# Matrix product followed by a per-channel decaying recurrence over time

A Trainium2 kernel in Tile, and a series of changes to it. Each change is traced through the code, then its result is given.

The kernel walks pairs of 512-step chunks and, for each pair, eight groups of 128 output columns; the last two chunks go singly. GpSimd DMAs cast `x` to BF16 into `xb`, Vector transposes it in 32×32 blocks into `xw`, and copies split that into `xt`, from which (or, in the first steps, partly from `xw` itself) TensorE accumulates eight products per 512 columns into PSUM tiles named `ps0` to `ps2` or the two spare banks. An unpaired tile is scanned by Vector straight from PSUM. A paired one is copied and scaled by Scalar, joined by GpSimd, scanned over odd steps with the squared decay, and then filled at even steps. Vector transposes the results into `ot` for the stores, except that TensorE transposes those of the last four tiles, `pin` keeps each engine in the order of the code and the `agenda` strings, and the framework adds semaphores and hands slots from one tile of a name to the next.

## The reference

~~~python
import numpy as np
def setup_inputs():
    B, S, D = (16, 2048, 1024)
    return {'x': np.random.randn(B, S, D).astype(np.float32), 'w': np.random.randn(D, D).astype(np.float32), 'decay': (0.9 * np.random.rand(D) + 0.05).astype(np.float32)}
def reference(x, w, decay):
    B, S, D = x.shape
    xw = x @ w
    out = np.zeros_like(xw)
    out[:, 0, :] = xw[:, 0, :].copy()
    for t in range(1, S):
        out[:, t, :] = decay[None, :] * out[:, t - 1, :] + xw[:, t, :]
    return out.astype(np.float32)
import numpy as _np_drawn
_drawn = setup_inputs
def setup_inputs():
    _np_drawn.random.seed(47498954)
    return _drawn()
~~~

## The kernel

This version passes the check below.

~~~python
import dataclasses
from contextlib import ExitStack
import concourse.bass as bass
import concourse.tile as tile
from concourse import mybir
from concourse._compat import with_exitstack
from concourse.masks import make_identity
FP32 = mybir.dt.float32
BF16 = mybir.dt.bfloat16
ALU = mybir.AluOpType
def _ap(ap_obj: bass.AP, new_ap, extra_offset=0):
    return dataclasses.replace(
        ap_obj,
        ap=[list(p) for p in new_ap],
        offset=ap_obj.offset + extra_offset,
    )
@with_exitstack
def kernel_body(
    ctx: ExitStack,
    tc: tile.TileContext,
    x: bass.AP,
    w: bass.AP,
    decay: bass.AP,
    out: bass.AP,
):
    nc = tc.nc
    pin = tc.keep_in_program_order
    B, S, D = x.shape
    assert w.shape == (D, D)
    NQ = 4
    P = 32
    CQ = D // NQ
    K = CQ // P
    M = K // 2
    TL = 512
    NJ = TL // P
    NC = S // TL
    R = K // 2
    CH = D // 2
    CR = CH // NQ
    const = ctx.enter_context(tc.tile_pool(name="const", bufs=1))
    sb = ctx.enter_context(tc.tile_pool(name="sb", bufs=1))
    psp = ctx.enter_context(tc.tile_pool(name="psp", bufs=1, space=bass.MemoryType.PSUM))
    turns = {}
    def ring(pool, name, count, shape, dtype=FP32):
        i = turns[name] = turns.get(name, -1) + 1
        return pool.tile(shape, dtype, name=f"{name}{i % count}")
    def quad(q):
        return slice(q * P, (q + 1) * P)
    chunks = [(b, c * TL) for b in range(B) for c in range(NC)]
    nch = len(chunks)
    groups = [[c, c + 1] for c in range(0, nch, 2)]
    for g in groups:
        assert chunks[g[0]][0] == chunks[g[1]][0]
    dec = const.tile([128, K], FP32, name="dec")
    squares = [const.tile([128, K], FP32, name="squares")]
    wsb = const.tile([128, K, K, NQ, P], BF16, name="wsb")
    wcols = wsb.rearrange("p k (h r) q i -> p k h q r i", h=2)
    def ot_tile(nj):
        return ring(sb, "ot", 4, [128, nj, CR])
    xb_of = {}
    xw_of = {}
    xt_of = {}
    def load(c, q, j0=0, j1=NJ):
        b, t0 = chunks[c]
        if c not in xb_of:
            xb_of[c] = ring(sb, "xb", 3, [128, NJ, CQ], BF16)
        pin(nc.gpsimd.dma_start(
            out=xb_of[c][quad(q), j0:j1],
            in_=_ap(x, [[D, P], [P * D, j1 - j0], [1, CQ]],
                    (b * S + t0 + j0 * P) * D + q * CQ)))
    def turn(c, j0=0, j1=NJ, m0=0, m1=M):
        if c not in xw_of:
            xw_of[c] = ring(sb, "xw", 2, [128, M, NJ, P, 2], BF16)
        src = xb_of[c][:, j0:j1].rearrange("p j c -> p (j c)").bitcast(FP32)
        dst = xw_of[c].rearrange("p m j i e -> p (m j i e)").bitcast(FP32)
        pin(nc.vector.transpose(
            out=dst.rearrange("p (m j i) -> p j m i", m=M, i=P)[:, j0:j1, m0:m1],
            in_=src.rearrange("p (j m c) -> p j m c", m=M, c=P)[:, :, m0:m1]))
    def part(c, copy, m0, m1, j0=0, j1=NJ):
        if c not in xt_of:
            xt_of[c] = ring(sb, "xt", 5, [128, M, 2, TL], BF16)
        src = xw_of[c][:, m0:m1, j0:j1].rearrange("p m j i e -> p m e (j i)")
        pin(copy(out=xt_of[c][:, m0:m1, :, j0 * P:j1 * P], in_=src))
    def matmul(ps, n, k, xt, t0=0, t1=TL, start=0, pairs=None):
        if pairs is None:
            rhs = xt[:, k // 2, k % 2, t0:t1]
        else:
            rhs = pairs[:, k // 2, t0 // P:t1 // P, :, k % 2].rearrange("p j i -> p (j i)")
        lhs = wsb[:, k, n].rearrange("p q i -> p (q i)")
        return pin(nc.tensor.matmul(
            out=ps[:, t0 % ps.shape[1]:][:, 0:t1 - t0],
            lhsT=lhs,
            rhs=rhs,
            start=(k == 0 and t0 == start),
            stop=(k == K - 1),
        ))
    last = {}
    class Tile:
        def __init__(self, g, n, ps, outlets):
            self.b, self.t0 = chunks[g[0]]
            self.T = TL * len(g)
            self.n, self.ps, self.outlets = n, ps, outlets
            self.paired = n % R != R - 1
            if len(tiles) in flips or len(tiles) - len(slots) in flips:
                self.paired = not self.paired
            self.turn = len(tiles)
            self.lot = sum(t.paired for t in tiles)
            self.prev = None if self.t0 == 0 else last[n]
            if self.t0 + self.T < S:
                last[n] = const.tile([128, 1], FP32, name=f"keep{n}", bufs=2)
                self.keep = last[n]
            else:
                self.keep = None
        @property
        def so(self):
            if not hasattr(self, "held"):
                self.held = sb.tile([128, 2 * TL + 2], FP32, name=f"so{self.turn % 4}")
            return self.held
        def decayed(self, *srcs):
            h = ring(sb, "h", 4, [128, TL])[:, 0:self.T // 2]
            size = self.T // 2 // len(srcs)
            for i, src in enumerate(srcs):
                pin(nc.scalar.activation(
                    out=h[:, i * size:(i + 1) * size], in_=src,
                    func=mybir.ActivationFunctionType.Copy,
                    scale=dec[:, self.n:self.n + 1]))
            return h
        def parts(self):
            return self.ps if isinstance(self.ps, tuple) else (self.ps,)
        def pair(self):
            if self.paired:
                self.copy()
                self.odd()
                self.zero()
                self.join()
        def copy(self):
            self.xs = sb.tile([128, 2 * TL], FP32, name=f"xs{self.lot % 3}")[:, 0:self.T]
            size = self.T // len(self.parts())
            for i, ps in enumerate(self.parts()):
                pin(nc.scalar.copy(out=self.xs[:, i * size:(i + 1) * size], in_=ps))
        def odd(self):
            size = self.T // len(self.parts())
            self.g = self.decayed(*[ps[:, 0:size:2] for ps in self.parts()])
        def zero(self):
            if self.prev is None:
                pin(nc.gpsimd.memset(self.so[:, 1:2], 0.0))
            else:
                pin(nc.scalar.copy(out=self.so[:, 1:2], in_=self.prev))
        def join(self):
            odds = self.xs[:, 1:self.T:2]
            pin(nc.gpsimd.tensor_tensor(out=odds, in0=self.g, in1=odds, op=ALU.add))
        def scan(self):
            T, n, so = self.T, self.n, self.so
            if self.paired:
                pin(nc.vector.tensor_tensor_scan(
                    out=so[:, 3:T + 2:2],
                    data0=squares[-1][:, n:n + 1].to_broadcast([128, T // 2]),
                    data1=self.xs[:, 1:T:2],
                    initial=0.0 if self.prev is None else self.prev,
                    op0=ALU.mult,
                    op1=ALU.add,
                ))
            else:
                size = T // len(self.parts())
                for i, ps in enumerate(self.parts()):
                    self.run(ps, i * size, size)
        def run(self, ps, t, size):
            n, so = self.n, self.so
            if t:
                before = so[:, t + 1:t + 2]
            else:
                before = 0.0 if self.prev is None else self.prev
            return pin(nc.vector.tensor_tensor_scan(
                out=so[:, t + 2:t + 2 + size],
                data0=dec[:, n:n + 1].to_broadcast([128, size]),
                data1=ps,
                initial=before,
                op0=ALU.mult,
                op1=ALU.add,
            ))
        def scan_half(self, half):
            size = self.T // 2
            self.run(self.ps[half], half * size, size)
        def complete(self):
            if self.paired:
                self.even()
                self.fill()
            if self.keep is not None:
                self.save()
        def even(self):
            self.h = self.decayed(self.so[:, 1:self.T + 1:2])
        def late(self, half):
            size = self.T // 2
            t = half * size
            h = ring(sb, "h", 4, [128, TL])[:, 0:size // 2]
            pin(nc.scalar.activation(
                out=h, in_=self.so[:, t + 1:t + size + 1:2],
                func=mybir.ActivationFunctionType.Copy,
                scale=dec[:, self.n:self.n + 1]))
            pin(nc.gpsimd.tensor_tensor(
                out=self.so[:, t + 2:t + size + 2:2], in0=h,
                in1=self.xs[:, t:t + size:2], op=ALU.add))
        def fill(self):
            T = self.T
            pin(nc.gpsimd.tensor_tensor(
                out=self.so[:, 2:T + 2:2], in0=self.h, in1=self.xs[:, 0:T:2], op=ALU.add))
        def save(self):
            pin(nc.scalar.copy(out=self.keep, in_=self.so[:, self.T + 1:self.T + 2]))
        def back(self, half=None):
            n, c0 = self.n, self.n % R * P
            for outlet in self.outlets:
                if half not in (None, outlet.half):
                    continue
                t0, nj = outlet.t0, outlet.nj
                pin(nc.vector.transpose(
                    out=outlet.ot[:, :, c0:c0 + P],
                    in_=self.so[:, 2 + t0:2 + t0 + nj * P].rearrange(
                        "p (i t) -> p i t", t=P)))
                outlet.missing.remove(n)
                if not outlet.missing:
                    outlet.store(self.b, self.t0)
    class Outlet:
        def __init__(self, ns, nj, half=0, queues=(nc.sync,), pieces=1):
            self.pieces = pieces
            self.ns, self.missing, self.half = ns, set(ns), half
            self.nj, self.t0, self.queues = nj, half * nj * P, queues
            self.ot = ot_tile(nj)
        def store(self, b, t0):
            n0 = self.ns[0]
            c0 = n0 % R * P
            size = len(self.ns) * P
            nj = self.nj // self.pieces
            for j in range(0, self.nj, nj):
                for i, q in enumerate((0, 2, 1, 3)):
                    pin(self.queues[i % len(self.queues)].dma_start(
                        out=_ap(out, [[D, P], [P * D, nj], [1, size]],
                                (b * S + t0 + self.t0 + j * P) * D
                                + n0 // R * CH + q * CR + c0),
                        in_=self.ot[quad(q), j:j + nj, c0:c0 + size]))
    room = [ot_tile(2 * NJ).rearrange("p j c -> p (j c)") for _ in range(2)]
    size = M * CH
    stage = {(0, 0): room[0][:, 0:size],
             (0, 1): room[0][:, size:size * 3 // 2].bitcast(BF16),
             (1, 0): room[1][:, 0:size // 2].bitcast(BF16),
             (1, 1): room[1][:, size // 2:size].bitcast(BF16)}
    def load_w(queues, h, e):
        for i, q in enumerate((0, 2, 1, 3)):
            pin(queues[i % len(queues)].dma_start(
                out=stage[h, e][quad(q)].rearrange("p (m d) -> p m d", m=M),
                in_=_ap(w, [[2 * D, P], [2 * P * D, M], [1, CH]],
                        (q * CQ + e) * D + h * CH)))
    def settle(h, e, m, copy):
        src = stage[h, e][:, m * CH:(m + 1) * CH]
        pin(copy(out=wcols[:, 2 * m + e, h],
                 in_=src.rearrange("p (q r i) -> p q r i", q=NQ, r=R)))
    wide = const.tile([128, TL], FP32, name="wide")
    idle = wide[:, 0:TL // 2].bitcast(BF16)
    spare = ring(psp, "spare", 1, [128, TL])
    rows = const.tile([128, 2, P], FP32, name="rows")
    seed = const.tile([128, 128], FP32, name="seed")
    load_w((nc.sync, nc.scalar), 0, 0)
    pin(nc.vector.memset(wide, 0.0))
    pin(nc.vector.memset(seed, 0.0))
    pin(nc.scalar.copy(out=seed[:, 0:1], in_=wide[:, 0:1]))
    gate = const.tile([128, 128], BF16, name="gate")
    pin(nc.vector.memset(gate, 0.0))
    def spin(count, by, on):
        for _ in range(count):
            pin(nc.tensor.matmul(out=spare, lhsT=by, rhs=on, start=True, stop=True))
    spin(5, seed, wide)
    H = NJ // 2
    cuts = (((0, H + 2), (H + 2, NJ)), ((0, H), (H, NJ)))
    cols = const.tile([128, 2, P], FP32, name="cols")
    def load_half(i):
        for q in range(NQ):
            load(i // 2, q, *cuts[i // 2][i % 2])
    def spin_on(q):
        pin(nc.scalar.copy(out=gate[quad(q), 0:1], in_=xb_of[0][quad(q), 0, 0:1]))
        spin(1, gate, idle)
    def load_part(i):
        load_w((nc.gpsimd,), *((0, 1), (1, 0), (1, 1))[i])
    def part_one(i, copy):
        part(i // 8, copy, i % 4, i % 4 + 1, *cuts[i // 8][i // 4 % 2])
    def settle_one(i, copy):
        settle(i // 8, i // 4 % 2, i % 4, copy)
    def await_settled(i):
        mark = const.tile([128, 1], BF16, name=f"mark{i}")
        h, e, m = i // 8, i // 4 % 2, i % 4
        pin(nc.gpsimd.tensor_copy(out=mark, in_=wsb[:, 2 * m + e, h * R, 0, 0:1]))
    def load_decays(i):
        pin(nc.vector.memset(rows, 0.0))
        for q in range(NQ):
            pin(nc.sync.dma_start(
                out=rows[q * P:q * P + R],
                in_=_ap(decay, [[P, R], [CH, 2], [1, P]], q * CR)))
    def decays(i):
        pin(nc.vector.transpose(out=cols, in_=rows))
        pin(nc.vector.tensor_copy(
            out=dec.rearrange("p (h r) -> p h r", h=2), in_=cols[:, :, 0:R]))
        square(0)
    def square(i):
        pin(nc.vector.tensor_tensor(
            out=squares[-1][:, 0:K], in0=dec, in1=dec, op=ALU.mult))
    def square_again(i):
        squares.append(ring(psp, "spare1", 1, [128, TL]))
        pin(nc.scalar.copy(out=squares[1][:, 0:K], in_=squares[0]))
    ident = const.tile([128, 128], FP32, name="ident")
    def identity(i):
        pin(nc.gpsimd.memset(ident, 0.0))
        pin(nc.gpsimd.affine_select(
            out=ident, in_=ident, compare_op=ALU.not_equal, fill=1.0, base=0,
            pattern=[[-1, 128]], channel_multiplier=1))
    finals = ()
    def bank(name, count):
        return ring(psp, name, count, [128, R, 128])
    def cross(rs, some, where):
        for i in some:
            for r in rs:
                t = 2 + i * 128
                pin(nc.tensor.transpose(
                    out=where[i][:, r], in_=tiles[len(slots) - R + r].so[:, t:t + 128], identity=ident))
    def finale():
        six, six_late = ring(psp, "ps", 3, [128, TL]), ring(psp, "ps", 3, [128, TL])
        seven, seven_late = ring(psp, "spare", 1, [128, TL]), ring(psp, "ps", 3, [128, 2 * TL])
        return ((six[:, 0:TL // 2], six_late[:, TL // 2:TL]),
                (seven[:, 0:TL // 2], (seven_late[:, 0:TL // 4], seven_late[:, TL:TL * 5 // 4])))
    def half_of(n, half, ks=range(K)):
        ps = finals[n % R - 2][half]
        t = half * (TL // 2)
        for k in ks:
            matmul(ps, n, k, xt_of[nch - 1], t, t + TL // 2, t)
    def piece(t0, t1, ks):
        return [matmul(finals[1][1][t0 * 4 // TL - 2], K - 1, k, xt_of[nch - 1], t0, t1, t0)
                for k in ks]
    def scan_piece(t0, t1):
        return tiles[-1].run(finals[1][1][t0 * 4 // TL - 2], t0, t1 - t0)
    def ending(i):
        b, t0 = chunks[-1]
        wides = [ring(sb, *spot, [128, NQ, R, P])
                 for spot in (("xb", 3), ("xb", 3), ("xb", 3), ("h", 4))]
        def take(i, copy, src, r0=0, r1=R):
            pin(copy(out=wides[i].rearrange("p q r i -> p r q i")[:, r0:r1],
                     in_=src[i][:, r0:r1].rearrange("p r (q i) -> p r q i", q=NQ)))
        def leave(i):
            pin(nc.sync.dma_start(
                out=_ap(out, [[D, 128], [1, CH]], (b * S + t0 + i * 128) * D + CH),
                in_=wides[i].rearrange("p q r i -> p (q r i)")))
        act, dve = nc.scalar.copy, nc.vector.tensor_copy
        top = R - 1
        low = {0: bank("spare1", 1)}
        end = TL * 3 // 4
        cross((1,), (0,), low)
        piece(TL // 2, end, range(K))
        cross((2, 0), (0,), low)
        take(0, act, low, 0, top)
        piece(end, TL, range(0, 2))
        high = {0: bank("spare", 1)}
        cross((top,), (0,), high)
        take(0, act, high, top)
        leave(0)
        low[1] = bank("ps", 3)
        cross((1, 2, 0, top), (1,), low)
        take(1, act, low)
        leave(1)
        first = scan_piece(TL // 2, end)
        for late in piece(end, TL, range(2, K)):
            tc.declare_no_dep(late.ins, first.ins, reason="the two quarters stand in different banks")
        scan_piece(end, TL)
        low.update({2: bank("ps", 3), 3: bank("spare1", 1)})
        cross((1, 0, 2), (2,), low)
        high.update({2: bank("spare", 1), 3: bank("ps", 3)})
        cross((top,), (2,), high)
        cross((1, 0, 2), (3,), low)
        take(2, act, low, 0, top)
        take(2, act, high, top)
        leave(2)
        take(3, dve, low, 0, top)
        cross((top,), (3,), high)
        take(3, dve, high, top)
        leave(3)
    slots = [(g, n) for g in groups[:-1] for n in range(K)]
    slots += [([c], n) for c in groups[-1] for n in range(K)]
    tiles = []
    def turn_and_load(c):
        turn(c)
        if 2 <= c < nch - 3:
            loads.extend((c + 3, q) for q in range(NQ))
    loads = [(c, q) for c in (2, 3, 4) for q in range(NQ)]
    deeds = {
        "P": lambda s: tiles[s % len(slots)].pair(),
        "S": lambda s: tiles[s % len(slots)].scan(),
        "C": lambda s: tiles[s % len(slots)].complete(),
        "B": lambda s: tiles[s % len(slots)].back(),
        "T": turn_and_load,
        "X": lambda c: part(c, nc.scalar.copy, 0, 2),
        "Y": lambda c: part(c, nc.scalar.copy, 2, M),
        "x": lambda c: part(c, nc.vector.tensor_copy, 0, 2),
        "y": lambda c: part(c, nc.vector.tensor_copy, 2, M),
        "W": lambda i: settle_one(i, nc.vector.tensor_copy),
        "w": lambda i: settle_one(i, nc.scalar.copy),
        "M": load_half,
        "U": load_part,
        "r": await_settled,
        "E": lambda i: turn(i // 8, *cuts[i // 8][i // 4 % 2], i % 4, i % 4 + 1),
        "F": lambda i: part_one(i, nc.vector.tensor_copy),
        "G": lambda i: part_one(i, nc.scalar.copy),
        "K": spin_on,
        "R": load_decays,
        "D": decays,
        "d": square_again,
        "I": identity,
        "V": ending,
        "l": lambda s: tiles[s % len(slots)].late(0),
        "m": lambda s: tiles[s % len(slots)].late(1),
        "p": lambda s: tiles[s % len(slots)].copy(),
        "g": lambda s: tiles[s % len(slots)].odd(),
        "z": lambda s: tiles[s % len(slots)].zero(),
        "j": lambda s: tiles[s % len(slots)].join(),
        "a": lambda s: tiles[s % len(slots)].scan_half(0),
        "b": lambda s: tiles[s % len(slots)].scan_half(1),
        "h": lambda s: tiles[s % len(slots)].even(),
        "c": lambda s: tiles[s % len(slots)].fill(),
        "k": lambda s: tiles[s % len(slots)].save(),
        "A": lambda s: tiles[s % len(slots)].back(0),
        "Z": lambda s: tiles[s % len(slots)].back(1),
        "L": lambda i: load(*loads.pop(0)) if loads else None,
    }
    agenda = {
        -99: "M0 U0 M1 M2 M3 U1 U2 w0 W1 w2 W3 K3 E0 E1 G0 E2 G1 E3 F2 G3 W4 w5 W6 W7 E4 E5 G4 E6 G5 E7 F6 G7 R E8 E9 G8 E10 G9 E11 F10 G11 E12 L E13 G12 L E14 G13 E15 L F14 G15 D",
        0: "",
        1: "",
        2: "",
        3: "W8 S1 p0 L g0 w9 z0 W12 W13 r8 w10 w11 p2 W14 L W15 L r15 z2 g2 L j0 j2",
        4: "",
        5: "S3 d L S0 p4 h0 k3 L c0 S2 g4 B3 L",
        6: "T2 B1 k0 p5 L g5 j4 B0 T3 h2 L k1 X2 L c2 k2 Y2 j5 S4 z5",
        7: "L p6 g6 L z4 h4 L S7",
        8: "",
        9: "B2 X3 j6 Y3 c4 S5 z6 h5 p8 c5 L g8 k4 k7 L S6 h6",
        10: "k5 T4",
        11: "L p9 c6 g9 B4 T5 p10 z8 j8 g10 B5",
        12: "L S8 Y4 B7 h8 j9 S9 L z9 L c8 S11 L k6 h9 p12",
        13: "g12 B8 L c9 L",
        14: "j12 B9 X4 j10 S12 z12",
        15: "X5 S13 L B11 p14 L h12 B6 L Y5 g14",
        16: "z10 c12 S10 T6 h10 c10 j14 B10 S14 p16 p15 z14 g15 g16 h14 j15 c14 B12",
        17: "S15 B13 Y6 j16 L z15 S16",
        18: "z17 T7 h15 B14 c15 z18 p17 B15 g17",
        19: "z16 p18 g18 j18 Y7 L",
        20: "h16 j17 c16 L S18 h18 X6 L p20 k18 g20 S19 k16 c18 S17",
        21: "h17 B16",
        22: "T8 X7 c17 j20 k17 z20 B17 L S20 p21 L",
        23: "g21 B18 k20 p22 B19 z21 h20 k19 g22 j21 j22 S21 S23",
        24: "",
        25: "S22 c20 L z22 h21 c21 Y8 p24",
        26: "g24 h22 T9 L",
        27: "B20 p25 B21 c22 B23 z24 p26 L g26 k22 j24 g25 k23 j25 B22 j26 k21 S24 X8 S25 z26 S26 h24 z25 h25 S27",
        28: "Y9 c24 B24 c25 B27 h26 c26",
        29: "L p28 X9 L p29 g28 B26 j28",
        30: "T10 S28 g29 X10 p30 B25 L",
        31: "S31 B31 L",
        32: "z28 z29 L h28 j29 g30 L j30 L L c28 S30 S29 B28",
        33: "h29 L",
        34: "p32 g32 c29 z30",
        35: "p33 j32 h30 B29 c30 S32 g33 j33 L L z32 Y10 p34 g34 T11 h32 X11 j34 L z33 B30 S33 h33 c32",
        36: "z34 L S35 L k32 p36 S34 c33 h34 T12",
        37: "k34",
        38: "k35 g36 L B35 k33 p37 g37 j36 B32 c34 L Y11 j37 S36 B33 L",
        39: "S37",
        40: "T13 z36 p38 z37 B34 L Y12 g38 S39 k36 L L j38 h36 X12 c36 h37 c37 B36 Y13 p40 z38 S38 B37",
        41: "g40 p41 k39 B39 T14 z40 g41",
        42: "",
        43: "j40 k38",
        44: "h38 c38 p42 k37 S40 L g42 z41 j41 j42 X13 S41 L S43",
        45: "L B38 h40 c40 X14 S42 B40 z42 L",
        46: "L h41 c41 p44 g44 h42 B41 p45 z44 j44 S44 g45 L h44 c42 p46 g46 B42 z45 z46 B43 j45 S45",
        47: "h45 Y14 j46 S46",
        48: "c44 h46 p48 S47 c45 c46 g48 B44 B45 B47 j48 B46 z48",
        -20: "z-20",
        -19: "p-20 g-20",
        -18: "j-20 S-19 S-20 k-19 B-19",
        -17: "h-20 k-20 c-20 S-18 k-18",
        -16: "I S-17 B-20 p-16 g-16 j-16",
        -15: "z-15 k-17 B-18 z-16",
        -14: "p-15 g-15 B-17 z-14 j-15",
        -13: "p-14 S-16 g-14 j-14 S-15 h-16 k-16 c-16",
        -12: "S-13 h-15 k-15 c-15 S-14 k-13",
        -11: "p-12 B-13 h-14 B-15 g-12 c-14 k-14 B-16",
        -10: "j-12 B-14 z-12 S-12 z-10 S-11",
        -9: "p-10 k-12 g-10 h-12 B-11 j-10 k-11",
        -8: "S-9 c-12 S-10 k-9",
        -7: "z-7 B-12 h-10 k-10 B-9 c-10 S-8",
        -6: "p-7 g-7 B-10 j-7 B-8",
        -5: "S-7 S-6 h-7 c-7",
        -4: "z-4 S-5 A-7",
        -3: "p-4 A-6 g-4 A-5 Z-7 Z-6 Z-5 j-4",
        -2: "S-3 S-4 l-4 m-4 a-2",
        -1: "a-1 b-2 V",
    }
    flips = (1, 13, 15, -19, -18, -11, -8, -6, -3, -2)
    later = {}
    begun = {"T": 12, "X": 11, "Y": 11}
    for c in range(5, nch):
        first = c // 2 * K
        ahead = (7, 6, 4) if c % 2 else (11, 10, 8)
        for letter, a in zip("TXY", ahead):
            if c >= begun[letter]:
                later.setdefault(first - a, []).append(f"{letter}{c}")
    def usual(s):
        paired = [t.paired for t in tiles]
        do = [f"P{s}"] if paired[s] else []
        if paired[s - 1]:
            do.append(f"S{s - 1}")
        if not paired[s]:
            do.append(f"S{s}")
        do.append(f"C{s - 1}")
        if paired[s - 2]:
            do.append(f"B{s - 2}")
        if not paired[s - 1]:
            do.append(f"B{s - 1}")
        return do + later.get(s, []) + ["L"] * (2 if len(loads) > NQ else 1)
    def rest(s):
        do = [f"S{s - 1}"] if tiles[s - 1].paired else []
        do.append(f"C{s - 1}")
        if tiles[s - 2].paired:
            do.append(f"B{s - 2}")
        return do + [f"B{s - 1}"] + later.get(s, []) + ["L"] * len(loads)
    def perform(do):
        for deed in do:
            deeds[deed[0]](int(deed[1:] or 0))
    perform(agenda[-99].split())
    spares = [spare] + [ring(psp, "spare1", 1, [128, TL])]
    for step, (g, n) in enumerate(slots):
        T = TL * len(g)
        left = step - len(slots)
        if n % R == 0:
            ns, nj = range(n, n + R), T // P
            if left == -2 * R:
                outlets = [Outlet(ns, H, half) for half in range(2)]
            else:
                pieces = 1 if left < -7 * R else 2 if left < -6 * R else nj // H
                outlets = [Outlet(ns, nj, pieces=pieces)]
        if left == -R:
            outlets = []
        if step == 0:
            heads = [ring(psp, "ps", 3, [128, T]) for _ in range(3)]
            firsts = [ps[:, 0:TL] for ps in heads] + [spares[0]]
            seconds = [ps[:, TL:T] for ps in heads] + [spares[1]]
            for j0, j1 in cuts[0]:
                for e in range(2):
                    for k in range(e, K, 2):
                        for i in range(R):
                            matmul(firsts[i], i, k, xt_of[0], j0 * P, j1 * P, j0 * P,
                                   pairs=None if e else xw_of[0])
            Q = cuts[1][0][1] * P
            for k0 in range(0, K, 2):
                for i in range(R):
                    for k in (k0, k0 + 1):
                        matmul(seconds[i], i, k, xt_of[1], 0, Q,
                               pairs=xw_of[1] if k0 < 4 else None)
            for i in range(R):
                for k in range(K):
                    matmul(seconds[i], i, k, xt_of[1], Q, TL, Q,
                           pairs=xw_of[1] if i < 2 else None)
        if step < R:
            ps = heads[n] if n < 3 else tuple(spares)
        else:
            if step == K + 1:
                ps = nexts
            elif step == R + 1:
                ps = fives
            elif left >= -2:
                finals = finals if left == -1 else finale()
                ps = finals[left + 2]
            elif len(g) == 2 or n % R < 3:
                ps = ring(psp, "ps", 3, [128, T])
            else:
                ps = ring(psp, "spare", 1, [128, TL])
            todo = [(k, l) for k in range(K) for l in range(len(g))]
            if step == R:
                todo = []
                fives = ring(psp, "ps", 3, [128, T])
                for e in range(2):
                    for i, one in enumerate((ps, fives)):
                        for k in range(e, K, 2):
                            for l in range(len(g)):
                                matmul(one[:, l * TL:(l + 1) * TL], n + i, k, xt_of[g[l]])
            elif step == R + 1:
                todo = []
            elif step < K:
                todo.sort(key=lambda kl: kl[0] % 2)
            elif step == K:
                todo = []
                nexts = (ring(psp, "spare", 1, [128, TL]), ring(psp, "ps", 3, [128, T])[:, TL:T])
                for l in range(len(g)):
                    for i, one in enumerate((ps[:, l * TL:(l + 1) * TL], nexts[l])):
                        for k in range(K):
                            matmul(one, n + i, k, xt_of.get(g[l]),
                                   pairs=xw_of[g[l]] if l or not i and k >= M else None)
            elif step == K + 1:
                todo = []
            if left == -2:
                for m, half in ((n, 0), (n + 1, 0), (n, 1)):
                    half_of(m, half)
            if left >= -2:
                todo = []
            if 40 <= step < 180:
                pin(nc.tensor.nop(hint="room", nofuse=True))
            for k, l in todo:
                matmul(ps[:, l * TL:(l + 1) * TL], n, k, xt_of[g[l]])
        tiles.append(Tile(g, n, ps, outlets))
        do = agenda.get(step, agenda.get(left) if left >= -20 else None)
        if do is None:
            do = usual(step)
        else:
            do = do.split()
            if left == -20:
                do = rest(step) + do
        perform(do)
    assert not loads
_INS = ['x', 'w', 'decay']
_OUTS = [((16, 2048, 1024), 'float32')]
def kernel(**inputs):
    import numpy as _np
    import concourse.bacc as _bacc
    import concourse.tile as _tile
    from concourse import mybir as _mybir
    from concourse.bass_utils import run_bass_kernel_spmd as _run
    nc = _bacc.Bacc("TRN2", target_bir_lowering=False, num_devices=1)
    arrays, args = {}, []
    for name in _INS:
        a = _np.ascontiguousarray(inputs[name])
        if a.dtype.kind in "iu":
            a = a.astype(_np.int64)
        arrays[f"in_{name}_dram"] = a
        args.append(nc.dram_tensor(f"in_{name}_dram", a.shape, _mybir.dt.from_np(a.dtype), kind="ExternalInput").ap())
    for i, (shape, dtype) in enumerate(_OUTS):
        dt = _mybir.dt.from_np(_np.dtype(dtype))
        args.append(nc.dram_tensor(f"out_{i}_dram", shape, dt, kind="ExternalOutput").ap())
    with _tile.TileContext(nc) as tc:
        kernel_body(tc, *args)
    r = _run(nc, [arrays], core_ids=[0])
    got = tuple(r.results[0][f"out_{i}_dram"] for i in range(len(_OUTS)))
    return got[0]
~~~

## The check

Each version is built for the chip and then run in the instruction-level simulator with its race detector on. The run must end, and the outputs must be finite and agree with the reference within bounds. A version can fail by a data race (a PSUM bank conflict among them), a semaphore race, a deadlock, NaN or inf, wrong values, a read of memory that it has not written, or a refusal by the build. The simulator fills memory that was never written with NaN and refuses most reads of bytes that still belong to an earlier tile. Tile gives a tile its slot at its first write; tiles of one tag take their slots in the order in which the code first writes them, while other ready work may be reordered; a deadlock over slots is found when the kernel is built.

## Change 1, to the kernel above

~~~diff
--- before.py
+++ after.py
@@ -539,7 +539,7 @@
             if left == -2 * R:
                 outlets = [Outlet(ns, H, half) for half in range(2)]
             else:
-                pieces = 1 if left < -7 * R else 2 if left < -6 * R else nj // H
+                pieces = 1 if left < -7 * R else nj // NJ
                 outlets = [Outlet(ns, nj, pieces=pieces)]
         if left == -R:
             outlets = []
@@ -577,6 +577,9 @@
                 ps = ring(psp, "ps", 3, [128, T])
             else:
                 ps = ring(psp, "spare", 1, [128, TL])
+            if step == K + 2:
+                for k in range(K):
+                    matmul(nexts[1], n - 1, k, xt_of[g[1]], pairs=None if k < M else xw_of[g[1]])
             todo = [(k, l) for k in range(K) for l in range(len(g))]
             if step == R:
                 todo = []
~~~

This sets the later store piece count to nj // NJ and, at step K + 2, issues the products for nexts[1] again from xt_of[g[1]] and xw_of[g[1]]. Two things are to be checked: whether nexts[1] is still held and unread while both sources hold their chunk, and whether Outlet.store covers each output row exactly once.

At step 8 `nexts` takes the tile named `ps2`, and `nexts[1]` gets the n = 1 products of chunk 3 from `xw_of[3]`. At step 10 `n - 1` is 1 and `g[1]` is 3, so the new loop forms the same eight products. For k 0 to 3 it reads m 0 and 1 of `xt_of[3]`, written by X3 in `agenda[9]`; for k 4 to 7 it reads `xw_of[3]`. Its k = 0 product has `start` set and overwrites, so nothing is doubled.

The readers p9 and g9 stand in `agenda[11]`. The next `xw1` is written by T5, also in `agenda[11]`, and the next `ps2` belongs to step 12. Every wait of the new matmuls points to earlier code, so they close no circle over slots.

In `store`, left −28, −24 and −20 have 32 row blocks, giving two pieces of 16; left −16 and −12 have 16, giving one piece. `range(0, self.nj, nj)` visits 0 and 16, or 0 alone, so each output row is stored once.

Verdict: it passes the check.

Result: the version passed the check.

## Change 2, to the kernel above

~~~diff
--- before.py
+++ after.py
@@ -495,8 +495,8 @@
         -5: "S-7 S-6 h-7 c-7",
         -4: "z-4 S-5 A-7",
         -3: "p-4 A-6 g-4 A-5 Z-7 Z-6 Z-5 j-4",
-        -2: "S-3 S-4 l-4 m-4 a-2",
-        -1: "a-1 b-2 V",
+        -2: "a-3 S-4 l-4 m-4 a-2",
+        -1: "a-1 b-3 b-2 V",
     }
     flips = (1, 13, 15, -19, -18, -11, -8, -6, -3, -2)
     later = {}
@@ -539,7 +539,7 @@
             if left == -2 * R:
                 outlets = [Outlet(ns, H, half) for half in range(2)]
             else:
-                pieces = 1 if left < -7 * R else 2 if left < -6 * R else nj // H
+                pieces = 1 if left < -7 * R else nj // NJ
                 outlets = [Outlet(ns, nj, pieces=pieces)]
         if left == -R:
             outlets = []
@@ -608,6 +608,8 @@
             if 40 <= step < 180:
                 pin(nc.tensor.nop(hint="room", nofuse=True))
             for k, l in todo:
+                if step==60 and k==3 and l==0:
+                    pin(nc.tensor.matmul(out=ps[:, 0:1024], lhsT=wsb[:, k, n].rearrange("p q i -> p (q i)"), rhs=xw_of[g[l]].rearrange("p a b c d -> p (a b c d)")[:,0:1024], start=False, stop=False))
                 matmul(ps[:, l * TL:(l + 1) * TL], n, k, xt_of[g[l]])
         tiles.append(Tile(g, n, ps, outlets))
         do = agenda.get(step, agenda.get(left) if left >= -20 else None)
~~~

This splits the scan of tile -3 into a-3 and b-3, changes the store piece count, and adds a 1024-column matmul from xw_of[g[l]] at step 60. Two things are to be checked: whether self.ps of tile -3 is a pair of halves that scan_half can index, and whether the added matmul is legal and leaves the sum in ps correct.

Tile −3 is step 261, with n = 5 and a single chunk, so `ring(psp, "ps", 3, [128, T])` gives it one `[128, 512]` tile. After step 9 only left −2 and −1 take tuples, from `finale()`. The first deed of `agenda[-2]` is now `a-3`, which calls `scan_half(0)` and passes `self.ps[half]` to `run`. On a single tile the index 0 picks one row of the partition axis and leaves the 512 columns as the leading dimension. In `run`, `out` and `data0` lead with 128 partitions, while `data1` leads with 512. The Trainium skill's SBUF page takes an operand's partitions from dim 0, so the scan's operands disagree and the build refuses the call.

The step-60 matmul is faulty too: it reads `xw_of[14]`, whose slot T16 claims at step 53, writes 1024 columns over two banks, and adds a foreign term. Slots are settled on leaving the `TileContext` block and encoding follows that, whereas `a-3` fails inside `kernel_body`, so it is met first.

Verdict: the build refuses it.

Result: the version was refused by the build.

~~~text
AssertionError: tensor_tensor_scan partition size mismatch: AP[0] has 128 partitions, AP[2] has 512 partitions
  line 531, in perform: deeds[deed[0]](int(deed[1:] or 0))
  line 420, in <lambda>: "a": lambda s: tiles[s % len(slots)].scan_half(0),
  line 184, in scan_half: self.run(self.ps[half], half * size, size)
  line 174, in run: return pin(nc.vector.tensor_tensor_scan(
~~~

## Change 3, on top of change 1

~~~diff
--- before.py
+++ after.py
@@ -539,7 +539,7 @@
             if left == -2 * R:
                 outlets = [Outlet(ns, H, half) for half in range(2)]
             else:
-                pieces = 1 if left < -7 * R else nj // NJ
+                pieces = 1 if left < -7 * R else 2 if left < -6 * R else nj // H
                 outlets = [Outlet(ns, nj, pieces=pieces)]
         if left == -R:
             outlets = []
@@ -596,11 +596,12 @@
             elif step == K:
                 todo = []
                 nexts = (ring(psp, "spare", 1, [128, TL]), ring(psp, "ps", 3, [128, T])[:, TL:T])
-                for l in range(len(g)):
-                    for i, one in enumerate((ps[:, l * TL:(l + 1) * TL], nexts[l])):
-                        for k in range(K):
-                            matmul(one, n + i, k, xt_of.get(g[l]),
-                                   pairs=xw_of[g[l]] if l or not i and k >= M else None)
+                for k0 in (0, M):
+                    for i, one in enumerate((ps[:, 0:TL], nexts[0])):
+                        for k in range(k0, k0 + M):
+                            matmul(one, n + i, k, xt_of[g[0]])
+                for k in range(K):
+                    matmul(ps[:, TL:2 * TL], n, k, None, pairs=xw_of[g[1]])
             elif step == K + 1:
                 todo = []
             if left == -2:
@@ -612,6 +613,8 @@
                 pin(nc.tensor.nop(hint="room", nofuse=True))
             for k, l in todo:
                 matmul(ps[:, l * TL:(l + 1) * TL], n, k, xt_of[g[l]])
+        if left == -3:
+            ps = (ps[:, 0:TL // 2], ps[:, TL // 2:TL])
         tiles.append(Tile(g, n, ps, outlets))
         do = agenda.get(step, agenda.get(left) if left >= -20 else None)
         if do is None:
~~~

This restores the store piece counts, reorders the step K products, leaves nexts[1] to step K + 2 alone, and splits ps of tile -3 into two halves. Two things are to be checked: whether nexts[1] receives its complete sum from live sources before tile 9 reads it, and whether scan over the two halves carries the state across their boundary.

Step 8 now writes `ps[:, 0:TL]` and `nexts[0]` from `xt_of[2]`, filled by X2 and Y2 in `agenda[6]`, and `ps[:, TL:2 * TL]` from `xw_of[3]`, filled by T3 there. `nexts[1]` gets its only eight products at step 10: k 0 to 3 from the half of `xt_of[3]` that X3 writes in `agenda[9]`, k 4 to 7 from `xw_of[3]`, with `start` at k = 0. Its `ps2` slot was tile 6's, read by p6 and g6 in `agenda[7]`. p9, g9 and T5, the next writer of `xw1`, all stand in `agenda[11]`, so the sum is complete and its sources are live.

Tile −3 is in `flips`, hence unpaired, with T = 512. `scan` sees two parts of 256. The first run starts from `prev` and writes `so[:, 2:258]`; the second takes `so[:, 257:258]`, the first run's last element, and writes `so[:, 258:514]`. Both are pinned on Vector, and the tracked read of `so` makes the second wait, so the state crosses the boundary intact.

Verdict: it passes the check.

Result: the version passed the check.
